# A change to a kernel

A Trainium2 kernel in raw Bass. Each change is traced through the code before it is run; then its result is given, and at the end why.

## The inputs

From the reference program:

~~~python
D_MODEL = 1024
BATCH = 1
SEQ = 256
DEPTH = 1
DEC_BATCH = 8
DEC_SEQ = 8
PAST_LEN = 1024
PAGE_SIZE = 128
HEAD_DIM = 64
NSA_HEADS = D_MODEL // 128
NSA_KV_GROUPS = 2
NSA_REP = NSA_HEADS // NSA_KV_GROUPS
CMP_BLOCK = 32
CMP_STRIDE = 16
CMP_HIDDEN = 2 * HEAD_DIM
SEL_BLOCK = 64
N_SEL = 16
WINDOW = 512
DIFF_HEADS = D_MODEL // 256
DIFF_DV = 2 * HEAD_DIM
ROT_DIM = HEAD_DIM // 4
ROPE_THETA = 500000.0
N_EXPERTS = 32
TOP_K = 4
D_FF = D_MODEL
SWIGLU_LIMIT = 7.0
SWIGLU_ALPHA = 1.702
RMS_EPS = 1e-5
Q_BLOCK = 128
SEL_Q_BLOCK = 32
EXPERT_BLOCK = 128
FORCE_BONUS = 1e4
SCALE = HEAD_DIM ** -0.5
Q_NSA_W = NSA_HEADS * HEAD_DIM
KV_NSA_W = 2 * NSA_KV_GROUPS * HEAD_DIM
GATE_NSA_W = 3 * NSA_HEADS
Q_DIFF_W = DIFF_HEADS * 2 * HEAD_DIM
V_DIFF_W = DIFF_HEADS * DIFF_DV
IN_COLS = Q_NSA_W + 3 * KV_NSA_W + GATE_NSA_W + 2 * Q_DIFF_W + V_DIFF_W + 2 * D_MODEL
kernel_name = 'nsa_diffattn_gated_moe_step'
~~~

The reference program's inputs, by name, type and shape:

~~~text
x_prompt: float32 [1, 256, 1024]
x_sample: float32 [8, 8, 1024]
cache_cmp_kv: float32 [1, 80, 128, 2, 2, 64]
cache_sel_kv: float32 [1, 80, 128, 2, 2, 64]
state_win_kv: float32 [1, 8, 512, 2, 2, 64]
cache_diff_k: float32 [1, 80, 128, 4, 2, 64]
cache_diff_v: float32 [1, 80, 128, 4, 128]
page_table: int32 [8, 8]
norm_mix: float32 [1, 1024]
w_in: float32 [1, 1024, 4888]
cmp_pe: float32 [1, 2, 32, 64]
w_cmp1: float32 [1, 2, 2048, 128]
w_cmp2: float32 [1, 2, 128, 64]
diff_lambda: float32 [1, 4, 64]
diff_subln: float32 [1, 128]
w_br_nsa: float32 [1, 512, 1024]
w_br_diff: float32 [1, 512, 1024]
w_out: float32 [1, 1024, 1024]
norm_ffn: float32 [1, 1024]
w_router: float32 [1, 1024, 32]
b_router: float32 [1, 32]
w_gate_up: float32 [1, 32, 1024, 2048]
b_gate_up: float32 [1, 32, 2048]
w_down: float32 [1, 32, 1024, 1024]
b_down: float32 [1, 32, 1024]
norm_final: float32 [1024]
~~~

## The kernel

This version passes the check below. Parts that the changes do not touch are left out, as marked.

~~~python
import numpy as np
import concourse.bass as bass
from concourse import mybir
from contextlib import ExitStack
F32 = mybir.dt.float32
BF16 = mybir.dt.bfloat16
I32 = mybir.dt.int32
U32 = mybir.dt.uint32
ALU = mybir.AluOpType
ACT = mybir.ActivationFunctionType
AX = mybir.AxisListType.X
D = 1024
KD = D // 128
SEQ = 256
NB, NT = 8, 8
NS = NB * NT
NTOK = SEQ + NS
ROWS = (128, 128, NS)
PAST, PAGE = 1024, 128
# ... lines 20 to 22 left out
HD = 64
SCALE = HD ** -0.5
EPS = 1e-5
CB, CS = 32, 16
NCP = (SEQ - CB) // CS + 1
NCC = (PAST + NT - CB) // CS + 1
SB = 64
NE, TOPK, DFF = 32, 4, 1024
LIM, ALPHA = 7.0, 1.702
LAMBDA0 = 0.8 - 0.6 * 1.0
NEG = -1e30
THETA = 500000.0
CHUNKS = ((0, 512), (512, 512), (1024, 280), (1304, 512), (1816, 512), (2328, 512),
          (2840, 512), (3352, 512), (3864, 512), (4376, 512))
P_CMP, P_SEL, P_WIN, P_GN, P_KD, P_VD, PW = 0, 256, 512, 768, 792, 1304, 1816
# ... lines 38 to 40 left out
def shape_constants():
    f = np.float32
    p = np.arange(128)
    tok = np.stack([p, 128 + p, PAST + p % NT])
    half = HD // 8
    inv = (f(THETA) ** (-np.arange(half, dtype=f) / f(half))).astype(f)
    ang = tok.astype(f)[:, :, None] * inv
# ... lines 48 to 55 stand in the diff
    a["cos"] = cos.transpose(1, 0, 2).reshape(128, -1)
    a["sin"] = sin.transpose(1, 0, 2).reshape(128, -1)
    kb, kt = np.arange(NS) // NT, np.arange(NS) % NT
    t = p % NT
    nsa = np.full((128, NB // 2, NS), NEG)
    for i in range(NB // 2):
        b = 2 * i + p // 64
        nsa[:, i] = np.where((kb[None] == b[:, None]) & (kt[None] <= t[:, None]), 0, NEG)
    a["newn"] = nsa.reshape(128, -1)
    dif = np.full((128, NB, NS), NEG)
    for b in range(NB):
        dif[:, b] = np.where((kb[None] == b) & (kt[None] <= t[:, None]), 0, NEG)
# ... lines 68 to 70 left out
    row, col = p[:, None], p[None]
    own = (row // 32 == col // 32) & (col % 32 < NT)
# ... lines 73 to 89 left out
    for group in (a, d):
        at, where = 0, {}
# ... lines 92 to 96 left out
class Steps:
    def __init__(self, eng, own, primed=()):
        self.eng, self.default, self.base, self.last = eng, own, {}, None
        self.n = {s.name: 1 for s in primed}
    def __call__(self, ins, sem=None):
        sem = sem or self.default
        self.n[sem.name] = self.n.get(sem.name, 0) + 1
        ins.then_inc(sem, 1)
        self.last = (sem, self.n[sem.name])
    def own(self):
        sem, n = self.last
        self.eng.wait_ge(sem, self.base.get(sem.name, 0) + n)
    def enter(self, i, per):
        self.start, self.per = dict(self.n), per
        self.base = {s: i * k for s, k in per.items()}
# ... lines 112 to 117 left out
        self.base, self.last = {}, None
def build(nc, io, const_a, at_a, const_b, at_b):
    ctx = ExitStack()
    with ctx:
        sem = lambda name: ctx.enter_context(nc.semaphore(name))
        arena = ctx.enter_context(nc.sbuf_tensor("arena", [128, 53200], F32))
        PS = ctx.enter_context(nc.psum_tensor("PS", [128, 8 * 512], F32))
        def at(off, *dims):
            n = int(np.prod(dims))
            v = arena[:, off:off + n]
            if len(dims) == 2:
                return v.rearrange("p (a b) -> p a b", b=dims[1])
            if len(dims) == 3:
                return v.rearrange("p (a b c) -> p a b c", b=dims[1], c=dims[2])
            if len(dims) == 4:
                return v.rearrange("p (a b c d) -> p a b c d", b=dims[1], c=dims[2], d=dims[3])
            return v
        def bank(k, n=512, off=0):
            return PS[:, 512 * k + off:512 * k + off + n]
# ... lines 137 to 143 left out
        hrows = at(18432, 3, 256)
        cmpT = at(18432, 4, 2, CS // 2, PAST // CS)
        kdT = at(18432, 4, PAST)
        xnT = at(22528, KD, NTOK)
        ropet = [at(25088 + 384 * k, 384) for k in range(4)]
# ... lines 149 to 156 stand in the diff
        winT, selT = at(31232, 2, WIN), at(32256, 2, PAST)
        proj = at(34304, 3, PW)
        onT, odT = at(39752, 4, NTOK), at(41032, 4, NTOK)
        cst = at(42312, const_a.shape[1])
        o = 42312 + const_a.shape[1]
        def alloc(*dims):
            nonlocal o
            o += int(np.prod(dims))
# ... lines 165 to 170 stand in the diff
        hid = alloc(2, 2, 126)
        kcT, vc = alloc(2, NCC), alloc(2, 128)
        pcT, w2 = alloc(2, 2, SEQ // 2), alloc(2, 64)
        gmix, sg, hb, peT = alloc(KD), alloc(1), alloc(2), alloc(CB)
        ssq, lam, lv = alloc(8), alloc(8), alloc(4)
        gates, gS = alloc(3, 24), alloc(NB // 2, 3)
        mx, nmx, sm, cf = alloc(2, 4), alloc(2, 4), alloc(4, 4), alloc(2, 4)
        dl, peraw = alloc(256), alloc(128)
        osm, onrm, odn = alloc(128), alloc(128), alloc(2, 128)
        pgs, mass, imp, dropm = alloc(NCC + 1), alloc(14, 4), alloc(14), alloc(14)
        smx, primer = alloc(8), alloc(16)
        zero = alloc(256)
        ptab = alloc(NB * NPAGE)[0:1, :].bitcast(I32)
        def const(name, *dims):
            off, n = at_a[name]
            return at(42312 + off, *(dims or (n,)))
        ident = const("ident")
# ... lines 188 to 193 left out
        def load(eng, name, dst, src, **kw):
            if name not in loaded:
                loaded[name] = [sem("load_" + name), 0]
            loaded[name][1] += 16
            eng.dma_start(dst, src, **kw).then_inc(loaded[name][0], 16)
        def arrived(eng, name):
            eng.wait_ge(loaded[name][0], loaded[name][1])
# ... lines 201 to 203 left out
        tp_full = sem("tp_full")
        tp_out = [sem("tp_out_act"), sem("tp_out_dve")]
# ... lines 206 to 209 left out
        squares = sem("squares")
        xn_stored = sem("xn_stored")
        xn_ready = sem("xn_ready")
        zeroed = sem("zeroed")
        roped = sem("roped")
# ... lines 215 to 222 stand in the diff
        def chunk_at(j):
            return {6: at(10240, KD, 512), 7: at(14336, KD, 512), 9: at(18432, KD, 512)}.get(j, wslot[CHUNK_SLOT[j]])
# ... lines 225 to 243 stand in the diff
                eng.wait_ge(sems[1], (n + 1) // 2)
        def pe_projection(pe, pairs, first, xnT=xnT):
            for n, (j0, j1) in enumerate(pairs):
                q = first + n
                for s, j in enumerate((j0, j1)):
# ... lines 249 to 274 left out
        l_tp, l_out = sem("l_tp"), [sem("l_out_act"), sem("l_out_dve")]
# ... lines 276 to 304 left out
        def sync_attention(sp, early):
# ... lines 306 to 308 left out
            def cmp_pages(i, first=False):
                for b in range(2):
                    for k in range(4):
                        for h in range(2):
# ... lines 313 to 315 left out
                            for q in range(2):
                                sp.dma_start(cmp_raw[64 * h:64 * h + 64, 4 * b + k].rearrange("p (m q d) -> p q m d", m=4, q=2)[:, q],
                                             cmp_d[bass.ds(pg, 1)].rearrange("a (p q) (m d) -> (a p) q m d", q=2, m=4)[:, q]).then_inc(cmp_in[2 * b + k // 2], 16)
            def sel_win_pages(i, first=False):
                for b in range(2):
                    for k in range(2):
                        for h in range(4):
# ... lines 323 to 325 left out
                            sp.dma_start(sel_raw[:, b, 4 * k + h], sel_d[bass.ds(pg, 1)].rearrange("a p n -> (a p) n")).then_inc(sel_in[2 * b + k], 16)
                for b in range(2):
                    sp.dma_start(win_raw[:, b], win_d[bass.ds(2 * i + b, 1)].rearrange("a (s p) n -> p (a s) n", p=128)).then_inc(win_in[b], 16)
            def dk_pages(i, b, first=False):
                for pg in range(NPAGE):
# ... lines 331 to 333 left out
                    sp.dma_start(dk_raw[:, pg], kd_d[bass.ds(page, 1)].rearrange("a p n -> (a p) n")).then_inc(dk_in[pg // 4], 16)
# ... lines 335 to 347 left out
        def pool_attention(pool, st):
            vd_d = io["cache_diff_v"][0].rearrange("n p h e -> n p (h e)")
            def values_in(i, b, first=False):
                for pg in range(NPAGE):
# ... lines 352 to 354 left out
                    pool.dma_start(dv_raw[b][pg], vd_d[bass.ds(page, 1)].rearrange("a p n -> (a p) n")).then_inc(dv_in[2 * b + pg // 4], 16)
            def queries_of(i, first=False):
                if not first:
                    past(pool, l_sc, i * 3)
                for src, dst in ((bd_raw, cur_raw), (bd_rot, cur_rot), (bd_dif, cur_dif)):
                    nc.gpsimd.tensor_copy(dst, src[:, bass.ds(2 * i, 2), :]).then_inc(l_cur, 1)
# ... lines 361 to 365 left out
            pool.wait_ge(tp_full, G_END)
# ... lines 367 to 373 left out
        def pe_attention(pe):
            out_done(pe, G_END - 1)
            with pe.Fori(0, PAIRS_OF_SEQ) as i:
                def tp(n, items, order=ident):
                    if n >= 2:
                        past(pe, l_out[n % 2], i * (L_TP // 2) + n // 2)
                    else:
                        past(pe, l_out[n % 2], i * (L_TP // 2))
                    for src, col in items:
                        r, c = src.shape[0], src.free_size()
                        last = nc.tensor.transpose(bank(n % 2)[0:c, col:col + r], src, order[0:r, 0:r])
                    last.then_inc(l_tp, 1)
                def keys_t(b):
                    for pg in range(NPAGE):
# ... lines 388 to 390 left out
                        if b == 1 and pg == 4:
                            pe.wait_ge(l_pn, i + 1)
                            nc.tensor.matmul(bank(2)[:, 0:NCC], const("rsum"), pn, start=True, stop=True).then_inc(l_grp, 1)
# ... lines 394 to 478 left out
                for br, n, j0 in ((1, NPAGE, 0), (2, WIN // PAGE, J_WIN), (0, 0, 0)):
                    raw = sel_raw if br == 1 else win_raw
                    for j in range(n + 1):
                        for b in range(2):
                            for g in range(2):
# ... lines 484 to 488 left out
                                elif br:
                                    base = (P_SEL if br == 1 else P_WIN) + 128 + 64 * g
# ... lines 491 to 502 left out
        def l_evac(eng, st, i, n, which, copy):
# ... lines 504 to 517 left out
            elif n < 8 or G_KD[1] <= n < G_KD[1] + 8:
# ... lines 519 to 525 left out
                st(copy(kdT[:, :, 128 * pg:128 * pg + 128], s4), l_out[which])
            elif G_P <= n < G_P + 3:
                if n < G_P + 2:
                    past(eng, l_pv, i * 3 + 1)
                j = {0: 0, 1: 4, 2: J_WIN}[n - G_P]
                st(copy(ptl[:, j:j + 4, :], s4), l_out[which])
            elif n == G_P + 3:
# ... lines 533 to 543 stand in the diff
                    s = src[:, 128 * b:128 * b + 128].rearrange("p (h x) -> p h x", h=4)[:, :, 0:NT]
                    st(nc.vector.tensor_scalar(d, s, sg, None, ALU.mult), l_out[which] if b else None)
            else:
                b = 0 if n < G_PD[1] else 1
                k = n - G_PD[b]
                past(eng, l_pv, i * 3 + 2 * b)
                if k < 2:
                    st(copy(ptl[:, 4 * k:4 * k + 4, :], s4), l_out[which])
                else:
                    st(copy(ptl[0:NS, J_NEW, :], src[0:NS, 0:128]), l_out[which])
        pn = alloc(NCC)
# ... lines 555 to 557 left out
        def act_attention(act, st):
            copy = lambda d, s: nc.scalar.activation(d, s, ACT.Copy)
            before, st = st, Steps(act, l_act, primed)
            with act.Fori(0, PAIRS_OF_SEQ) as i:
# ... lines 562 to 573 left out
                for c in range(2):
                    ins = nc.scalar.activation(hid[:, c], bank(2)[:, 4 * NCC * c:4 * NCC * (c + 1)].rearrange("p (g n) -> p g n", g=2),
# ... lines 576 to 593 left out
        def dve_attention(dve, st):
# ... lines 595 to 597 left out
            with dve.Fori(0, PAIRS_OF_SEQ) as i:
# ... lines 599 to 610 left out
                def dif_norm(b):
                    st(V.reciprocal(lcf[:, 3 + b:4 + b], lsum[:, 3 + b:4 + b]))
                    past(dve, l_pv, i * 3 + 1 + 2 * b)
                    st.own()
                    st(V.tensor_scalar(onrm, pv_dif, lcf[:, 3 + b:4 + b], None, ALU.mult), l_pv_out)
                    st(V.memset(lcf[:, 7:8], 0.0), l_on)
                    dve.wait_ge(l_join, i * 2 + b + 1)
                    st(V.tensor_copy(osq[:, b], joined), l_osq)
# ... lines 619 to 703 left out
        br_n, br_d = at(10240, 4, D), at(14336, 4, D)
# ... lines 705 to 777 left out
        def block_weights(eng, e, s, u):
            role, j = s // 4, s % 4
            dst, arrival = wring[role][:, 2 * j:2 * j + 2, :], e_in[s]
            if role < 2:
                src = wgu[e, :, 2 * j:2 * j + 2, D * role:D * role + D]
            else:
                src = wdn[e, :, j // 2, 2 * (j % 2):2 * (j % 2) + 2, :]
                if u:
                    dst, arrival = wdown2[j], e2_in[j]
            if not isinstance(e, int):
                src = src.rearrange("a p k n -> (a p) k n")
            eng.dma_start(dst, src).then_inc(arrival, 16)
        GATE_UP, DOWN = range(8), range(8, 12)
        def sync_merge(sp):
            def gate_chunk(j):
                c0, w = CHUNKS[j]
                sp.dma_start(chunk_at(j), w_in[:, :, c0:c0 + w]).then_inc(w_arrived[CHUNK_SLOT[j]], 16)
# ... lines 795 to 799 left out
            load(sp, "xn5", xnT5.rearrange("p k n -> p (k n)"), xn_dram)
# ... lines 801 to 803 left out
            past(sp, l_out[1], PAIRS_OF_SEQ * L_TP // 2)
            load(sp, "late", cstb, io["const_b"])
            load(sp, "late", gffn, io["norm_ffn"].rearrange("a (p k) -> p (a k)", k=KD))
            load(sp, "late", wr, io["w_router"][0].rearrange("(p k) e -> p k e", k=KD))
            load(sp, "late", rb, io["b_router"].to_broadcast([128, NE]))
            load(sp, "late", nfin, io["norm_final"].rearrange("(a n) -> a n", a=1).to_broadcast([128, D]))
            for s in range(3):
# ... lines 811 to 817 stand in the diff
                load(sp, "late", x5[0:ROWS[t], t, :], x_rows[t])
            load(sp, "wout", w_out, io["w_out"][0].rearrange("(k p) n -> p k n", p=128))
            sp.wait_ge(br_full, 5)
            for s in GATE_UP:
# ... lines 822 to 851 left out
        def pool_moe(pool, st):
# ... lines 853 to 855 left out
            def bias_rows(u, b):
                G.tensor_copy(bsel[u][0:96], b.to_broadcast([96, BS])).then_inc(bias_row[u], 1)
# ... lines 858 to 866 left out
        def pe_merge(pe):
            def tp(n, items):
                if n >= 2:
                    pe.wait_ge(m_out[n % 2], n // 2)
                for src, col in items:
                    r, c = src.shape[0], src.free_size()
                    last = nc.tensor.transpose(bank(n % 2)[0:c, col:col + r], src, ident[0:r, 0:r])
                last.then_inc(m_tp, 1)
# ... lines 875 to 925 left out
            mask = lambda t: msk16[0:ROWS[t], NE * t:NE * t + NE]
# ... lines 927 to 936 left out
            nc.tensor.matmul(bank(4)[:, 0:NE], nb[0:NE], dispatch_const("before")[0:NE], start=True, stop=True)
# ... lines 938 to 1026 left out
            def last_pair(i):
# ... lines 1028 to 1036 left out
                nc.tensor.transpose(bank(0)[:, 0:128], hg[:, 0:128], ident).then_inc(x_tp, 1)
# ... lines 1038 to 1060 left out
        def act_merge(act, st):
# ... lines 1062 to 1095 left out
            def picked_out(p):
                act.wait_ge(pick_full, p + 1)
                past(act, x_tp, p)
                for h in range(2):
                    A(hg[:, 512 * h:512 * h + 512], bank(h), ACT.Copy).then_inc(hg_ready, 1)
# ... lines 1101 to 1105 left out
            with act.Fori(0, more + NE // 2) as i:
                for u in range(2):
                    act.wait_ge(g1_ready, i * 2 + (u + 1))
                    A(sg1, g1, ACT.Sigmoid, scale=ALPHA).then_inc(sg_ready, 1)
# ... lines 1110 to 1113 left out
                    A(aT[u], bank(1 + 2 * u).rearrange("p (k n) -> p k n", k=4), ACT.Copy).then_inc(a_out, 1)
                    past(act, yb_full, i * 2 + (u + 1))
                    A(ypair[64 * u:64 * u + 64, 0:512], bank(6 + u)[0:64], ACT.Copy)
                    A(ypair[64 * u:64 * u + 64, 512:D], bank(6 + u)[64:128], ACT.Copy).then_inc(y_ready, 1)
# ... lines 1118 to 1121 left out
            def root(t):
                r = ROWS[t]
                act.wait_ge(var8, t + 1)
                st(A(ssf[0:r, 3 + t:4 + t], ssf[0:r, 3 + t:4 + t], ACT.Sqrt), root8)
# ... lines 1126 to 1128 left out
        def dve_merge(dve, st):
# ... lines 1130 to 1215 left out
            def steps_over(out, src, ge):
                cmp = ALU.is_ge if ge else ALU.is_gt
# ... lines 1218 to 1338 left out
        def _(sp):
            def store(dst, src):
                nonlocal n_stored
                n_stored += 16
                sp.dma_start(dst, src).then_inc(stored, 16)
            def load_chunk(j):
                c0, w, slot = *CHUNKS[j], CHUNK_SLOT[j]
                sp.dma_start(chunk_at(j)[:, :, 0:w], w_in[:, :, c0:c0 + w]).then_inc(w_arrived[slot], 16)
# ... lines 1347 to 1360 left out
            sp.dma_start(xn_dram, xnT.rearrange("p k n -> p (k n)")).then_inc(xn_stored, 16)
# ... lines 1362 to 1370 left out
            sp.wait_ge(gates_ready, 1)
# ... lines 1372 to 1394 left out
            for b in range(NB):
                for h in range(8):
                    load(sp, "gS", gS[64 * (b % 2) + 8 * h:64 * (b % 2) + 8 * h + 8, b // 2, :],
                         gate_dram[NT * b:NT * b + NT, 3 * h:3 * h + 3])
            sync_attention(sp, False)
        @block.gpsimd
        def _(pool):
            st = Steps(pool, pool_own)
            for v in (bd_raw, bd_rot, bd_dif, proj[64:128, 2], qraw[64:128, 2], qrot[64:128, 2], qdif[64:128, 2]):
                st(nc.gpsimd.memset(v, 0.0))
                st.own()
            nc.gpsimd.memset(zero, 0.0).then_inc(zeroed, 1)
# ... lines 1407 to 1412 stand in the diff
            def tp(n, items):
                if n >= 2:
                    pe.wait_ge(tp_out[n % 2], n // 2)
                for src, col in items:
                    r, c = src.shape[0], src.free_size()
                    last = nc.tensor.transpose(bank(n % 2)[0:c, col:col + r], src, ident[0:r, 0:r])
                last.then_inc(tp_full, 1)
            arrived(pe, "const")
# ... lines 1421 to 1429 left out
            for n, (t, what) in enumerate(qk_groups):
# ... lines 1431 to 1434 left out
                pe.wait_ge(roped, {"raw": 0, "rot": 1, "dif": 4, "kd": 5, "kc": 3}[what])
                src = {"raw": qraw[0:r, t], "rot": qrot[0:r, t], "dif": qdif[0:r, t], "kd": proj[0:r, t, P_KD:P_KD + 512]}
                if what == "kc":
                    cols = [P_SEL, P_WIN] + ([P_CMP, P_CMP + 128] if t < 2 else [])
                    tp(G_QK + n, [(proj[0:r, t, c:c + 128], r * k) for k, c in enumerate(cols)])
                else:
                    tp(G_QK + n, [(src[what][:, 128 * k:128 * k + 128], r * k) for k in range(4)])
# ... lines 1442 to 1486 stand in the diff
                    for k, rows in enumerate((pcT[:, c, 0, l:l + CS // 2 * (NCP - 1) + 1:CS // 2],
                                              pcT[:, c, 1, l:l + CS // 2 * (NCP - 1) + 1:CS // 2],
                                              peT[:, c * (CB // 2) + l:c * (CB // 2) + l + 1])):
                        last = nc.tensor.matmul(bank(7)[32 * k:32 * k + rows.free_size(), 128 * c:128 * c + 128], rows, w1[:, c, l, :],
                                                start=(l == 0), stop=(l == CB // 2 - 1))
                last.then_inc(ph_full, 1)
            def hidden_t():
                pe.wait_ge(ph_out, 1)
                for c in range(2):
                    for k, n in ((0, NCP), (1, NCP), (2, 1)):
                        col = 256 + 48 * c + 16 * k
                        last = nc.tensor.transpose(bank(7)[:, col:col + n], hrows[0:n, k, 128 * c:128 * c + 128],
                                                   ident[0:n, 0:n])
                last.then_inc(ph_full, 1)
            def compressed():
                pe.wait_ge(ph_out, 2)
                for g in range(2):
                    nc.tensor.matmul(bank(7)[64 * g:64 * g + 64, 352:352 + NCP], w2[:, 0, :], hid[:, 0, g, 0:NCP], start=True, stop=True)
                for g in range(2):
# ... lines 1506 to 1513 stand in the diff
                    arrived(pe, "w1")
# ... lines 1515 to 1534 stand in the diff
                j = PAIRS[q][s]
                eng.wait_ge(pj_full, 5 * (q % 3) + 2 * s + which + 1)
                place(copy, st, j, which, bank(proj_bank(q, 2 * s + which)), 128, which)
            eng.wait_ge(pj_full, 5 * (q % 3) + 5)
            place(copy, st, PAIRS[q][which], 2, bank(proj_bank(q, 4))[64 * which:64 * which + 64], 64, which)
        def place(copy, st, j, t, src, r, which):
            w = CHUNKS[j][1]
            src = src[:, 0:w]
            if j == 0:
                dst = qraw[0:r, t].rearrange("p (r g d) -> p r g d", r=4, g=2)
                src = src.rearrange("p (g r d) -> p r g d", r=4, g=2)
            elif j == 3:
                dst = qdif[0:r, t]
            else:
                off = {1: P_CMP, 2: P_WIN, 4: P_KD, 5: P_VD}[j]
                dst = proj[0:r, t, off:off + w]
            st(copy(dst, src), pj_out[which])
        def qk_out(st, n, which, copy):
# ... lines 1553 to 1577 left out
            for k, (d, s) in enumerate(parts):
                st(copy(d, s), tp_out[which] if k == len(parts) - 1 else None)
        def prompt_evac(eng, st, u, which, copy):
            if u >= 2:
                eng.wait_ge(pv_full, u - 1)
            for j in range(unit_groups(u)):
                g = G_UNIT[u] + j
# ... lines 1585 to 1601 stand in the diff
            copy = lambda d, s: nc.scalar.activation(d, s, ACT.Copy)
            def root(v):
                n = st.n.get("root_ready", 0) + 1
                act.wait_ge(var_ready, n)
                st(nc.scalar.activation(v, v, ACT.Sqrt), root_ready)
            for t in range(3):
                arrived(act, f"x{t}")
                st(nc.scalar.activation(at(31232 + 1024 * t, 1024)[0:ROWS[t]], xin[0:ROWS[t], t, :], ACT.Square,
                                        accum_out=ssq[0:ROWS[t], t:t + 1]), squares)
            arrived(act, "const")
            for n in (0, 2, 4):
                t, r = n // 2, ROWS[n // 2]
                root(ssq[0:r, 3 + t:4 + t])
                act.wait_ge(tp_full, n + 1)
                for k in range(4):
                    st(nc.scalar.activation(xnT[:, k, 128 * t:128 * t + r], bank(0)[:, r * k:r * k + r], ACT.Copy,
                                            scale=gmix[:, k:k + 1]), tp_out[0] if k == 3 else None)
            act.wait_ge(pool_own, 7)
            for q in range(3):
                projection_out(act, st, q, 0, copy)
                if q == 1:
                    act.wait_ge(pj_out[0], 6)
                    act.wait_ge(pj_out[1], 6)
                    nc.scalar.activation(gates, proj[:, :, P_GN:P_GN + 24], ACT.Sigmoid).then_inc(gates_ready, 1)
            act.wait_ge(tp_full, G_PE + 1)
            st(copy(peT, bank(0)[:, 0:CB]), tp_out[0])
            for n in range(15):
                if (G_QK + n) % 2 == 0:
                    act.wait_ge(tp_full, G_QK + n + 1)
                    qk_out(st, n, 0, copy)
            act.wait_ge(lam_sums, 1)
            nc.scalar.activation(lam[:, 2:4], lam[:, 0:2], ACT.Exp).then_inc(lam_exp, 1)
            def compress():
                act.wait_ge(ph_full, 3)
                hT = bank(7)[:, 256:352].rearrange("p (c k n) -> p c k n", c=2, n=16)
                st(copy(hb, hT[:, :, 2, 0]))
                st.own()
                for c in range(2):
                    last = nc.scalar.activation(hid[:, c, :, 0:NCP], hT[:, c, 0:2, 0:NCP], ACT.Gelu_apprx_tanh, bias=hb[:, c:c + 1])
                st(last, ph_out)
# ... lines 1642 to 1673 stand in the diff
            st = Steps(dve, dve_own)
            V = nc.vector
            def rstd(dst, src, n):
                st(V.tensor_scalar(dst, src, 1.0 / n, EPS, ALU.mult, ALU.add), var_ready)
                dve.wait_ge(root_ready, st.n["var_ready"])
                st(V.reciprocal(dst, dst))
                st.own()
            for t in range(3):
                r = ROWS[t]
                dve.wait_ge(squares, t + 1)
                rstd(ssq[0:r, 3 + t:4 + t], ssq[0:r, t:t + 1], D)
# ... lines 1685 to 1690 left out
                dve.wait_ge(tp_full, n + 1)
# ... lines 1692 to 1701 left out
            copy = V.tensor_copy
# ... lines 1703 to 1729 left out
            rope(heads(proj[:, :, P_KD:P_KD + 512]), heads(proj[:, :, P_KD:P_KD + 512]), 8)
            for n in range(15):
                if (G_QK + n) % 2 == 1:
                    dve.wait_ge(tp_full, G_QK + n + 1)
                    qk_out(st, n, 1, copy)
            dve.wait_ge(lam_exp, 1)
            st(V.tensor_tensor(lam[:, 4:5], lam[:, 3:4], lam[:, 2:3], ALU.subtract))
            st.own()
            st(V.tensor_scalar(lam[:, 4:5], lam[:, 4:5], LAMBDA0, None, ALU.subtract))
            st(V.memset(lv[:, 0:2], 1.0))
# ... lines 1740 to 1765 stand in the diff
                    st(V.tensor_tensor(c, c, lv, ALU.mult))
                else:
                    br = {"cmp": 0, "sel": 1, "win": 2}[kind]
                    st(V.tensor_tensor(c, c, gates[:, t, 12 * g:12 * g + 12].rearrange("p (r b) -> p r b", b=3)[:, :, br], ALU.mult))
                    if kind == "cmp":
# ... lines 1771 to 1815 stand in the diff
        'w_br_diff', 'w_out', 'norm_ffn', 'w_router', 'b_router', 'w_gate_up', 'b_gate_up', 'w_down', 'b_down',
        'norm_final']
_OUTS = [('y_prompt', (1, SEQ, D)), ('y_sample', (NB, NT, D)),
         ('new_cmp_kv_prompt', (1, 1, SEQ, 2, 2, HD)), ('new_cmp_kv_sample', (1, NB, NT, 2, 2, HD)),
         ('new_sel_kv_prompt', (1, 1, SEQ, 2, 2, HD)), ('new_sel_kv_sample', (1, NB, NT, 2, 2, HD)),
         ('new_win_kv_prompt', (1, 1, WIN, 2, 2, HD)), ('new_win_kv_sample', (1, NB, WIN, 2, 2, HD)),
         ('new_diff_k_prompt', (1, 1, SEQ, 4, 2, HD)), ('new_diff_k_sample', (1, NB, NT, 4, 2, HD)),
         ('new_diff_v_prompt', (1, 1, SEQ, 4, 128)), ('new_diff_v_sample', (1, NB, NT, 4, 128))]
def kernel(**inputs):
# ... lines 1825 to 1830 left out
    arrays, io = {}, {}
    for name in _INS:
        a = _np.ascontiguousarray(inputs[name])
        arrays["in_" + name] = a
        io[name] = nc.dram_tensor("in_" + name, a.shape, _mybir.dt.from_np(a.dtype), kind="ExternalInput").ap()
    for name, a in (("const_a", const_a), ("const_b", const_b)):
        arrays["in_" + name] = a
        io[name] = nc.dram_tensor("in_" + name, a.shape, _mybir.dt.from_np(a.dtype), kind="ExternalInput").ap()
    for name, shape in _OUTS:
        io[name] = nc.dram_tensor("out_" + name, shape, F32, kind="ExternalOutput").ap()
# ... lines 1841 to 1843 left out
~~~

## The check

Each version is built for the chip and then run in the instruction-level simulator with its race detector on. The run must end, and the outputs must be finite and agree with the reference within bounds. A version can fail by a data race, a semaphore race, a deadlock, NaN or inf, wrong values, a read of memory that it has not written, or a refusal by the build. The simulator fills memory that was never written with NaN and refuses most reads of bytes that still belong to an earlier tile.

## Change 1, to the kernel above

~~~diff
--- before.py
+++ after.py
@@ -48,8 +48,7 @@
     cos, sin = np.cos(ang).astype(f), np.sin(ang).astype(f)
     a = {}
     a["ident"] = np.eye(128)
-    k = np.arange(SEQ)
-    a["causal"] = np.where(k[None, None] <= tok[:2, :, None], 0, NEG).transpose(1, 0, 2).reshape(128, -1)
+    a["tri"] = np.where(p[None] <= p[:, None], 0, NEG)
     ends = np.arange(NCP) * CS + CB - 1
     a["cmpm"] = np.where(ends[None, None] <= tok[:2, :, None], 0, NEG).transpose(1, 0, 2).reshape(128, -1)
     a["cmpv"] = (tok[:2] >= CB - 1).T
@@ -149,8 +148,8 @@
         ebuf = at(22528, 2048)
         ptb = at(24576, 2048)
         qraw, qrot, qdif = (at(26624 + 1536 * k, 3, 512) for k in range(3))
-        ons, ods = at(19456, 2, 512), at(20480, 2, 4, 128)
-        pvt = at(21504, 512)
+        probs = [at(o1, 1024) for o1 in (22528, 23552, 19456)]
+        ods, osq2 = at(20480, 2, 512), at(21504, 1024)
         cmp_raw = at(14336, NPAGE, 512)
         dk_raw = at(26624, NPAGE, 512)
         qTraw, qTrot, qTd = (at(31232 + 1024 * k, 4, SEQ) for k in range(3))
@@ -165,6 +164,7 @@
             assert o <= 53200, o
             return at(o - int(np.prod(dims)), *dims)
         cmat = alloc(128)
+        ident16, seen16, cmpm16 = (alloc(n // 2).bitcast(BF16) for n in (128, 256, 32))
         bd_raw, bd_rot, bd_dif = alloc(NB, 64), alloc(NB, 64), alloc(NB, 128)
         cur_raw, cur_rot, cur_dif = alloc(2, 64), alloc(2, 64), alloc(2, 128)
         ksT, kwT, kdnT = alloc(NTOK), alloc(NTOK), alloc(4, NTOK)
@@ -215,8 +215,8 @@
         gates_ready = sem("gates_ready")
         lam_sums, lam_exp, lam_done = sem("lam_sums"), sem("lam_exp"), sem("lam_done")
         ph_full, ph_out, pkv_full, pkv_out = (sem(n) for n in ("ph_full", "ph_out", "pkv_full", "pkv_out"))
-        s_full, s_read, nmx_ready, e_ready = (sem(n) for n in ("s_full", "s_read", "nmx_ready", "e_ready"))
-        pv_full, pv_read = sem("pv_full"), sem("pv_read")
+        s_full, nmx_ready, e_ready, p_ready = (sem(n) for n in ("s_full", "nmx_ready", "e_ready", "p_ready"))
+        pv_full, nsa_out, dif_out, masks_ready = sem("pv_full"), sem("nsa_out"), sem("dif_out"), sem("masks_ready")
         od_ready = sem("od_ready")
         CHUNK_SLOT = (0, 1, 2, 3, 0, 1, 2, 3, 0, 1)
         CHUNK_USE = (1, 1, 1, 1, 2, 2, 2, 2, 3, 3)
@@ -225,19 +225,26 @@
         PAIRS = tuple((2 * q, 2 * q + 1) for q in range(5))
         def proj_bank(q, slot):
             return (2, 3, 5, 6, 4 if q % 2 == 0 else 7)[slot]
-        UNITS = [(kind, t, g) for t in range(2) for kind in ("sel", "win", "cmp", "dif") for g in range(2)]
+        UNITS = [(kind, t, g) for t, kinds in enumerate((("sel", "dif", "win", "cmp"), ("dif", "sel", "win", "cmp"))) for kind in kinds for g in range(2)]
+        NSA_LAST, DIF_LAST = [UNITS.index(("cmp", t, 1)) for t in range(2)], [UNITS.index(("dif", t, 1)) for t in range(2)]
         def unit_keys(u):
             kind, t, _ = UNITS[u]
             return NCP if kind == "cmp" else 128 * (t + 1)
         def unit_groups(u):
             kind, t, _ = UNITS[u]
-            return 1 if kind == "cmp" else t + 1
+            return 1 if kind in ("cmp", "dif") else t + 1
+        def unit_scores(u):
+            kind, t, _ = UNITS[u]
+            b0 = 512 * (2 + 2 * (u % 2))
+            return PS[:, b0:b0 + (1024 if kind == "dif" or t and kind != "cmp" else 512)].rearrange("p (m k) -> p m k", m=4)[:, :, 0:unit_keys(u)]
+        def unit_probs(u):
+            return probs[u % 3][:, 0:4 * unit_keys(u)].rearrange("p (m k) -> p m k", m=4)
         qk_groups = [(t, what) for t in range(3) for what in ("raw", "rot", "dif", "kd", "kc")]
         G_PE = 6
         G_QK = G_PE + 1
         G_UNIT = [G_QK + len(qk_groups) + sum(unit_groups(v) for v in range(u)) for u in range(len(UNITS) + 1)]
         G_OUT = G_UNIT[-1]
-        G_END = G_OUT + 4
+        G_END = G_OUT + 2
         def out_done(eng, n, sems=tp_out):
             eng.wait_ge(sems[0], n // 2 + 1)
             if n >= 1:
@@ -533,11 +540,11 @@
                 st(copy(ptl[0:NS, J_NEW:J_NEW + 2, :], s4[0:NS, 0:2]))
                 st(copy(ptl[0:NCC, J_NEW + 2, :], s4[0:NCC, 2]), l_out[which])
             elif n == G_O:
-                for par in range(2):
+                for g in range(2):
                     for b in range(2):
-                        d = onT[64 * par:64 * par + 64, :, bass.ds(i * 16 + (SEQ + NT * b), NT)]
-                        s = src[64 * par:64 * par + 64, 64 * b:64 * b + 64].rearrange("p (k r t) -> p k r t", r=2, t=NT)[:, :, par]
-                        st(copy(d, s), l_out[which] if par and b else None)
+                        d = onT[64 * g:64 * g + 64, :, bass.ds(i * 16 + (SEQ + NT * b), NT)]
+                        s = src[64 * g:64 * g + 64, 64 * b + 32 * g:64 * b + 32 * g + 32].rearrange("p (r t) -> p r t", t=NT)
+                        st(copy(d, s), l_out[which] if g and b else None)
             elif n == G_OD:
                 for b in range(2):
                     d = odT[:, :, bass.ds(i * 16 + (SEQ + NT * b), NT)]
@@ -811,7 +818,8 @@
                 load(sp, "bias", b32[32 * s:32 * s + 32, 0:2 * D], io["b_gate_up"][0])
                 load(sp, "bias", b32[32 * s:32 * s + 32, 2 * D:3 * D], io["b_down"][0])
             sp.wait_ge(pj_full, 20)
-            load(sp, "br", br_n, io["w_br_nsa"][0].rearrange("(k p) n -> p k n", p=128))
+            for g in range(2):
+                load(sp, "br", br_n[64 * g:64 * g + 64], io["w_br_nsa"][0].rearrange("(g r d) n -> g d r n", g=2, r=4)[g])
             load(sp, "br", br_d, io["w_br_diff"][0].rearrange("(k p) n -> p k n", p=128))
             sp.wait_ge(pj_full, 25)
             for t in range(3):
@@ -1407,6 +1415,11 @@
             for k, s in enumerate(primed):
                 nc.gpsimd.memset(primer[:, k:k + 1], 0.0).then_inc(s, 1)
             pool.wait_ge(zeroed, 1)
+            nc.gpsimd.memset(seen16[:, 0:128], 0.0).then_inc(masks_ready, 1)
+            arrived(pool, "const")
+            nc.gpsimd.tensor_copy(ident16, ident).then_inc(masks_ready, 1)
+            nc.gpsimd.tensor_copy(seen16[:, 128:256], const("tri")).then_inc(masks_ready, 1)
+            nc.gpsimd.tensor_copy(cmpm16[:, 0:2 * NCP], const("cmpm")).then_inc(masks_ready, 1)
             pool_attention(pool, st)
         @block.tensor
         def _(pe):
@@ -1442,45 +1455,49 @@
             def scores(u):
                 kind, t, g = UNITS[u]
                 if u >= 2:
-                    pe.wait_ge(s_read, u - 1)
-                nk = unit_keys(u)
-                b0 = 512 * (2 + 2 * (u % 2))
+                    pe.wait_ge(e_ready, u - 1)
+                nk, out = unit_keys(u), unit_scores(u)
+                mask = cmpm16[:, NCP * t:NCP * t + NCP] if kind == "cmp" else seen16[:, 256 - nk:256]
                 for m in range(4):
-                    out = PS[:, b0 + 256 * m:b0 + 256 * m + nk]
                     if kind == "dif":
                         h, c = 2 * g + m % 2, m // 2
                         q, k = qTd[64 * c:64 * c + 64, h], kdnT[64 * c:64 * c + 64, h, 0:nk]
                     else:
                         q = (qTraw if kind == "cmp" else qTrot)[64 * g:64 * g + 64, m]
                         k = {"sel": ksT, "win": kwT, "cmp": kcT.rearrange("p b n -> p (b n)")}[kind][64 * g:64 * g + 64, 0:nk]
-                    last = nc.tensor.matmul(out, q[:, 128 * t:128 * t + 128], k, start=True, stop=True)
+                    nc.tensor.matmul(out[:, m], q[:, 128 * t:128 * t + 128], k, start=True, stop=False)
+                    last = nc.tensor.matmul(out[:, m], ident16, mask, start=False, stop=True)
                 last.then_inc(s_full, 1)
             def probs_t(u):
-                nk, e0 = unit_keys(u), 1024 * (u % 2)
-                pe.wait_ge(e_ready, u + 1)
-                for j in range(unit_groups(u)):
-                    w = min(128, nk)
-                    tp(G_UNIT[u] + j, [(ebuf[:, e0 + m * nk + 128 * j:e0 + m * nk + 128 * j + w], 128 * m) for m in range(4)])
+                p = unit_probs(u)
+                pe.wait_ge(p_ready, u + 1)
+                if UNITS[u][0] == "dif":
+                    tp(G_UNIT[u], [(p[:, h, 128 * j:128 * j + 128], 256 * j + 128 * h) for j in range(UNITS[u][1] + 1) for h in range(2)])
+                else:
+                    w = min(128, unit_keys(u))
+                    for j in range(unit_groups(u)):
+                        tp(G_UNIT[u] + j, [(p[:, m, 128 * j:128 * j + w], 128 * m) for m in range(4)])
             def values(u):
                 kind, t, g = UNITS[u]
                 out_done(pe, G_UNIT[u + 1] - 1)
-                if u >= 2:
-                    pe.wait_ge(pv_read, u - 1)
-                ng, dv = unit_groups(u), 128 if kind == "dif" else 64
-                rows = NCP if kind == "cmp" else 128
-                for m in range(4):
-                    for j in range(ng):
-                        p0 = 1024 * (u % 2) + 512 * j + 128 * m
-                        if kind == "cmp":
-                            v = vc[0:NCP, 0, 64 * g:64 * g + 64]
-                        elif kind == "dif":
-                            h = 2 * g + m % 2
-                            v = proj[:, j, P_VD + 128 * h:P_VD + 128 * h + 128]
-                        else:
-                            base = (P_SEL if kind == "sel" else P_WIN) + 128 + 64 * g
-                            v = proj[:, j, base:base + 64]
-                        last = nc.tensor.matmul(bank(6 + u % 2)[:, dv * m:dv * m + dv], ptb[0:rows, p0:p0 + 128], v,
-                                                start=(j == 0), stop=(j == ng - 1))
+                p0 = 1024 * (u % 2)
+                if kind == "dif":
+                    if t and g == 0:
+                        pe.wait_ge(dif_out, 1)
+                    for h in range(2):
+                        for j in range(t + 1):
+                            head, c0 = 2 * g + h, p0 + 256 * j + 128 * h
+                            last = nc.tensor.matmul(bank(7)[:, 128 * head:128 * head + 128], ptb[:, c0:c0 + 128],
+                                                    proj[:, j, P_VD + 128 * head:P_VD + 128 * head + 128], start=(j == 0), stop=(j == t))
+                else:
+                    if t and kind == "sel" and g == 0:
+                        pe.wait_ge(nsa_out, 1)
+                    for j in range(unit_groups(u)):
+                        base = (P_SEL if kind == "sel" else P_WIN) + 128 + 64 * g
+                        v = vc[0:NCP, 0, 64 * g:64 * g + 64] if kind == "cmp" else proj[:, j, base:base + 64]
+                        rows = min(128, unit_keys(u))
+                        last = nc.tensor.matmul(bank(6)[64 * g:64 * g + 64], v, ptb[0:rows, p0 + 512 * j:p0 + 512 * j + 512],
+                                                start=(kind == "sel" and j == 0), stop=(kind == "cmp"))
                 last.then_inc(pv_full, 1)
             def hidden(c):
                 for l in range(CB // 2):
@@ -1506,8 +1523,9 @@
                     last = nc.tensor.matmul(bank(7)[0:NCP, 368 + 64 * g:432 + 64 * g], hid[:, 1, g, 0:NCP], w2[:, 1, :], start=True, stop=True)
                 last.then_inc(pkv_full, 1)
             out_done(pe, G_QK + 14)
+            pe.wait_ge(masks_ready, 4)
             n = len(UNITS)
-            for s in range(n + 2):
+            for s in range(n + 3):
                 if s < n:
                     scores(s)
                 if s == 0:
@@ -1515,20 +1533,20 @@
                     hidden(0)
                 if s == 3:
                     compressed()
-                if 1 <= s <= n:
-                    probs_t(s - 1)
+                if 2 <= s <= n + 1:
+                    probs_t(s - 2)
                 if s == 1:
                     hidden(1)
                 if s == 3:
                     pe.wait_ge(pkv_out, 1)
-                if s >= 2:
-                    values(s - 2)
+                if s == n + 2:
+                    pe.wait_ge(od_ready, 1)
+                    for t in range(2):
+                        tp(G_OUT + t, [(ods[:, t, 128 * k:128 * k + 128], 128 * k) for k in range(4)])
+                if s >= 3:
+                    values(s - 3)
                 if s == 2:
                     hidden_t()
-            pe.wait_ge(od_ready, 1)
-            for t in range(2):
-                tp(G_OUT + 2 * t, [(ons[:, t, 128 * k:128 * k + 128], 128 * k) for k in range(4)])
-                tp(G_OUT + 2 * t + 1, [(ods[:, t, k, :], 128 * k) for k in range(4)])
             pe_attention(pe)
         def projection_out(eng, st, q, which, copy):
             for s in range(2):
@@ -1585,17 +1603,14 @@
                 if g % 2 == which:
                     eng.wait_ge(tp_full, g + 1)
                     rows = min(128, unit_keys(u))
+                    w = 256 * (UNITS[u][1] + 1) if UNITS[u][0] == "dif" else 512
                     p0 = 1024 * (u % 2) + 512 * j
-                    st(copy(ptb[0:rows, p0:p0 + 512], bank(g % 2)[0:rows, :]), tp_out[which])
-        def prompt_out(st, g, t, k, which):
-            src = bank(g % 2).rearrange("p (k n) -> p k n", k=4)
-            dst = (onT if k == 0 else odT)[:, :, 128 * t:128 * t + 128]
-            if k == 0:
-                ins = nc.scalar.activation(dst, src, ACT.Copy) if which == 0 else nc.vector.tensor_copy(dst, src)
-            else:
-                ins = (nc.scalar.activation(dst, src, ACT.Copy, scale=sg) if which == 0
-                       else nc.vector.tensor_scalar(dst, src, sg, None, ALU.mult))
-            st(ins, tp_out[which])
+                    st(copy(ptb[0:rows, p0:p0 + w], bank(g % 2)[0:rows, 0:w]), tp_out[which])
+        def prompt_out(st, t, which):
+            src = bank((G_OUT + t) % 2).rearrange("p (k n) -> p k n", k=4)
+            dst = odT[:, :, 128 * t:128 * t + 128]
+            st(nc.scalar.activation(dst, src, ACT.Copy, scale=sg) if which == 0
+               else nc.vector.tensor_scalar(dst, src, sg, None, ALU.mult), tp_out[which])
         @block.scalar
         def _(act):
             st = Steps(act, act_own)
@@ -1642,32 +1657,40 @@
                 act.wait_ge(pkv_full, 1)
                 st(copy(kcT.rearrange("p b n -> p (b n)")[:, 0:NCP], bank(7)[:, 352:352 + NCP]))
                 st(copy(vc[0:NCP, 0, :], bank(7)[0:NCP, 368:496]), pkv_out)
+            def exps(u):
+                s, p = unit_scores(u), unit_probs(u)
+                act.wait_ge(nmx_ready, u + 1)
+                if u >= 3:
+                    act.wait_ge(tp_full, G_UNIT[u - 2])
+                if u >= 4:
+                    act.wait_ge(p_ready, u - 3)
+                for m in range(4):
+                    st(nc.scalar.activation(p[:, m], s[:, m], ACT.Exp, bias=nmx[:, u % 2, m:m + 1], scale=SCALE,
+                                            accum_out=sm[:, u % 4, m:m + 1]), e_ready if m == 3 else None)
+            act.wait_ge(xn_stored, 16)
             n = len(UNITS)
-            for s in range(n + 1):
+            for s in range(n + 3):
                 if s == 2:
                     act.wait_ge(ph_full, 2)
                     for k, rows in ((0, NCP), (1, NCP), (2, 1)):
                         st(copy(hrows[0:rows, k], bank(7)[32 * k:32 * k + rows, 0:256]), ph_out if k == 2 else None)
                 if s == 3:
                     compress()
-                if s >= 1:
-                    prompt_evac(act, st, s - 1, 0, copy)
                 if s < n:
-                    nk, e0 = unit_keys(s), 1024 * (s % 2)
-                    act.wait_ge(nmx_ready, s + 1)
-                    if s >= 4:
-                        act.wait_ge(pv_read, s - 3)
-                    for m in range(4):
-                        e = ebuf[:, e0 + m * nk:e0 + (m + 1) * nk]
-                        st(nc.scalar.activation(e, e, ACT.Exp, bias=nmx[:, s % 2, m:m + 1], scale=SCALE,
-                                                accum_out=sm[:, s % 4, m:m + 1]), e_ready if m == 3 else None)
-            root(ssq)
-            for t in range(2):
-                for k in range(2):
-                    g = G_OUT + 2 * t + k
-                    if g % 2 == 0:
-                        act.wait_ge(tp_full, g + 1)
-                        prompt_out(st, g, t, k, 0)
+                    exps(s)
+                if 2 <= s <= n + 1:
+                    prompt_evac(act, st, s - 2, 0, copy)
+                if s - 3 == DIF_LAST[1]:
+                    root(ssq)
+                if s == n + 2:
+                    for t in range(2):
+                        if (G_OUT + t) % 2 == 0:
+                            act.wait_ge(tp_full, G_OUT + t + 1)
+                            prompt_out(st, t, 0)
+                if s - 3 in NSA_LAST:
+                    t = NSA_LAST.index(s - 3)
+                    act.wait_ge(pv_full, s - 2)
+                    st(copy(onT[:, :, 128 * t:128 * t + 128], bank(6).rearrange("p (k n) -> p k n", k=4)), nsa_out)
             act_attention(act, st)
         @block.vector
         def _(dve):
@@ -1740,26 +1763,17 @@
             st.own()
             st(V.tensor_copy(lv[:, 2:4], lam[:, 4:5].to_broadcast([128, 2])))
             st(V.scalar_tensor_tensor(cmat, const("c1"), lam[:, 4:5], const("c0"), ALU.mult, ALU.add), lam_done)
-            def masked(u):
-                kind, t, g = UNITS[u]
-                nk, e0, b0 = unit_keys(u), 1024 * (u % 2), 512 * (2 + 2 * (u % 2))
+            def maxima(u):
                 dve.wait_ge(s_full, u + 1)
-                if u >= 2:
-                    dve.wait_ge(tp_full, G_UNIT[u - 1])
-                m = (const("cmpm", 2, NCP) if kind == "cmp" else const("causal", 2, SEQ))[:, t, 0:nk]
-                e = ebuf[:, e0:e0 + 4 * nk].rearrange("p (m k) -> p m k", m=4)
-                s = PS[:, b0:b0 + 1024].rearrange("p (m k) -> p m k", m=4)[:, :, 0:nk]
-                st(V.tensor_tensor(e, s, m.unsqueeze(1).to_broadcast([128, 4, nk]), ALU.add), s_read)
-                st.own()
-                st(V.reduce_max(mx[:, u % 2], e, AX))
+                st(V.reduce_max(mx[:, u % 2], unit_scores(u), AX))
                 st.own()
                 if u >= 2:
                     dve.wait_ge(e_ready, u - 1)
                 st(V.tensor_scalar(nmx[:, u % 2], mx[:, u % 2], -SCALE, None, ALU.mult), nmx_ready)
-            def combine(u):
+            def weigh(u):
                 kind, t, g = UNITS[u]
-                c = cf[:, u % 2]
-                dve.wait_ge(pv_full, u + 1)
+                c, p = cf[:, u % 2], unit_probs(u)
+                dve.wait_ge(e_ready, u + 1)
                 st(V.reciprocal(c, sm[:, u % 4]))
                 st.own()
                 if kind == "dif":
@@ -1771,45 +1785,39 @@
                         st.own()
                         st(V.tensor_scalar(c, c, const("cmpv")[:, t:t + 1], None, ALU.mult))
                 st.own()
+                st(V.tensor_tensor(p, p, c.unsqueeze(2).to_broadcast([128, 4, unit_keys(u)]), ALU.mult), None if kind == "dif" else p_ready)
                 if kind == "dif":
-                    pv = bank(6 + u % 2).rearrange("p (m e) -> p m e", m=4)
-                    tm = pvt.rearrange("p (m e) -> p m e", m=4)
-                    st(V.tensor_tensor(tm, pv, c.unsqueeze(2).to_broadcast([128, 4, 128]), ALU.mult), pv_read)
                     st.own()
-                    st(V.tensor_tensor(ods[:, t, 2 * g:2 * g + 2, :], tm[:, 0:2], tm[:, 2:4], ALU.add))
-                else:
-                    pv = bank(6 + u % 2)[:, 0:256].rearrange("p (m e) -> p m e", m=4)
-                    dst = ons[:, t, 256 * g:256 * g + 256].rearrange("p (m e) -> p m e", m=4)
-                    out = dst if kind == "sel" else pvt[:, 0:256].rearrange("p (m e) -> p m e", m=4)
-                    st(V.tensor_tensor(out, pv, c.unsqueeze(2).to_broadcast([128, 4, 64]), ALU.mult), pv_read)
-                    if kind != "sel":
+                    st(V.tensor_tensor(p[:, 0:2], p[:, 0:2], p[:, 2:4], ALU.add), p_ready)
+            def dif_norm():
+                st(V.tensor_tensor(osq2, ods.rearrange("p t e -> p (t e)"), ods.rearrange("p t e -> p (t e)"), ALU.mult))
+                st.own()
+                st(V.reduce_sum(ssq, osq2.rearrange("p (a e) -> p a e", e=128), AX))
+                st.own()
+                rstd(ssq, ssq, 128)
+                o8 = ods.rearrange("p t (h e) -> p (t h) e", e=128)
+                st(V.tensor_tensor(o8, o8, ssq.unsqueeze(2).to_broadcast([128, 8, 128]), ALU.mult), od_ready)
+            dve.wait_ge(gates_ready, 1)
+            n = len(UNITS)
+            for s in range(n + 3):
+                if 1 <= s <= n:
+                    weigh(s - 1)
+                if s < n:
+                    maxima(s)
+                if 2 <= s <= n + 1:
+                    prompt_evac(dve, st, s - 2, 1, copy)
+                if s - 3 in DIF_LAST:
+                    t = DIF_LAST.index(s - 3)
+                    dve.wait_ge(pv_full, s - 2)
+                    st(copy(ods[:, t], bank(7)), dif_out)
+                    if t:
                         st.own()
-                        st(V.tensor_tensor(dst, dst, out, ALU.add))
-                st.own()
-            dve.wait_ge(gates_ready, 1)
-            dve.wait_ge(xn_stored, 16)
-            n = len(UNITS)
-            for s in range(n + 2):
-                if s < n:
-                    masked(s)
-                if 1 <= s <= n:
-                    prompt_evac(dve, st, s - 1, 1, copy)
-                if s >= 2:
-                    combine(s - 2)
-            sq = at(24576, 1024)
-            st(V.tensor_tensor(sq, ods.rearrange("p t h e -> p (t h e)"), ods.rearrange("p t h e -> p (t h e)"), ALU.mult))
-            st.own()
-            st(V.reduce_sum(ssq, sq.rearrange("p (a e) -> p a e", e=128), AX))
-            st.own()
-            rstd(ssq, ssq, 128)
-            o8 = ods.rearrange("p t h e -> p (t h) e")
-            st(V.tensor_tensor(o8, o8, ssq.unsqueeze(2).to_broadcast([128, 8, 128]), ALU.mult), od_ready)
-            for t in range(2):
-                for k in range(2):
-                    g = G_OUT + 2 * t + k
-                    if g % 2 == 1:
-                        dve.wait_ge(tp_full, g + 1)
-                        prompt_out(st, g, t, k, 1)
+                        dif_norm()
+                if s == n + 2:
+                    for t in range(2):
+                        if (G_OUT + t) % 2 == 1:
+                            dve.wait_ge(tp_full, G_OUT + t + 1)
+                            prompt_out(st, t, 1)
             dve_attention(dve, st)
 _INS = ['x_prompt', 'x_sample', 'cache_cmp_kv', 'cache_sel_kv', 'state_win_kv', 'cache_diff_k', 'cache_diff_v',
         'page_table', 'norm_mix', 'w_in', 'cmp_pe', 'w_cmp1', 'w_cmp2', 'diff_lambda', 'diff_subln', 'w_br_nsa',
~~~

### Trace

1. Inventory.
- Constants: "causal" (512 columns) becomes "tri" (128).
- Arena: `probs` gets three 1024-word buffers at 22528, 23552 and 19456. `ods` is at 20480 and `osq2` at 21504; `ons` and `pvt` go. `ident16`, `seen16` and `cmpm16` are allocated.
- Semaphores: `s_read` and `pv_read` go; `p_ready`, `nsa_out`, `dif_out` and `masks_ready` come.
- Units are reordered, dif has one transpose group, and `G_END` is `G_OUT + 2`.
- `G_O` evacuation and the `br_n` load use a (group, d) row layout.
- Pool builds masks. PE adds masks by matmul, transposes weighted probabilities and accumulates NSA in bank 6 and dif in bank 7. ACT and DVE loops move one stage.

2. Space: constants fall by 384 words and allocations grow by 64+128+16 = 208, so the top falls. The bf16 views hold 128, 256 and 32 elements; `cmpm16` uses 30. Its t=1 slice starts 30 bytes in, which is 2-byte aligned.

3. Masks. Is anything read unwritten? Pool zeros `seen16[:, 0:128]`, waits for "const", and copies ident, tri and cmpm, with four increments. `pe.wait_ge(masks_ready, 4)` needs all four, so Q7 skew does not matter. For nk=128, `seen16[:, 256-nk:256]` is tri; for nk=256 it is zeros then tri. Both match causality. Zero times about -1e30 stays finite. A fully masked cmp row has equal scores, so exp gives 1, and `cmpv` removes it.

4. Do the score starts erase one another? For t=0 sel, four 128-column regions share bank 2. Each m issues start=True and then its mask with start=False before the next m, so a later clear meets only finished sums. For dif, m=0,1 (rows 0-63) use the first bank and m=2,3 (rows 64-127) the second, with a full-height mask matmul between. Within one unit, no two half-height row tiles meet in a bank.

5. Bank 6. Units are 0,1 sel; 2,3 dif; 4,5 win; 6,7 cmp; 8,9 dif; 10,11 sel; 12,13 win; 14,15 cmp. Only sel j=0 starts. Group 0 owns quadrants 0-1 and group 1 quadrants 2-3, so the second start spares the first group. Interleaved dif goes to bank 7. The PSUM page's rule that clearing is per bank and quadrant supports this. Values(10), at s=13, waits `nsa_out` 1, set by ACT at s=10 after `pv_full` 8.

6. Bank 7. The compression work ends with `pkv_out`, waited at s=3; dif values(2) comes at s=5. Each head finishes before the next start. DVE copies at s=6 after `pv_full` 4, and values(8), at s=11, waits `dif_out` 1. The second copy precedes `od_ready`.

7. Probability slots. exps(3) reuses slot 0 and waits `tp_full` `G_UNIT[1]`, so unit 0 is transposed. exps(4) reuses `sm` slot 0 and waits `p_ready` 1, after weigh(0). exps(15) waits `G_UNIT[13]`, the end of unit 12. Each unit raises `p_ready` once: dif's first multiply uses the default semaphore, then own(), then the add. With m%2 as head and m//2 as component, adding 0:2 and 2:4 is the lambda difference.

8. DVE loses `wait_ge(xn_stored, 16)`. Can it overwrite xnT (22528 to 25088) during the store? Its first write to `probs` waits `e_ready`, which follows ACT's own `xn_stored` wait. Its ptb write waits `tp_full`, which follows `p_ready`. The chain holds. Slot 19456 starts above hrows' end, 19200; `osq2` ends at 22528.

9. Groups. G_QK=7, first unit group 22; t=0 adds 8 and t=1 adds 2+4+4+2=12, so G_OUT=42 and G_END=44. `out_done(43)` asks 22 from each side, matching 22 even and 22 odd groups. Dif at t=1 fills 512 columns: 256j+128h ends at 512.

10. Deadlock, first trips. At s=0 PE scores(0), DVE maxima(0), ACT exps(0). At s=1 weigh(0). At s=2 probs_t(0) and its evacuation. At s=3 PE waits `ph_out` 2; ACT runs compress before exps(3), fed by hidden_t at s=2. Then `pkv_out` and values(0).

11. A middle trip and the last. At s=12 DVE takes `pv_full` 10 and asks for a root. ACT reaches `root(ssq)` after exps(12) and evac(10), whose inputs DVE gave earlier. At s=18 PE waits `od_ready`, set from s=12, transposes groups 42 and 43, then runs values(15). ACT evacuates 42, DVE 43, and ACT waits `pv_full` 16. No cycle appears.

12. PSUM tail. PE never waits `nsa_out` 2, and ACT's last bank 6 read follows its `tp_out` increment. In pe_attention, transpose n=2 waits `l_out[0]` of group 0, an ACT instruction behind that read in a strict FIFO. A bank 6 write after that is covered; the first such line is left out.

13. SBUF tail. `pool.wait_ge(tp_full, G_END)` used to imply every values() had finished. Now values(15) follows the last transposes and still reads ptb from 25600 to 26112. A Pool write there would be unordered. The addresses of `dv_raw` and the following Pool lines are left out, so this stays a possibility. The printed `queries_of` writes only `cur_*`, which prompt values do not read.

14. Output layout. Values write bank 6 row 64g+d, column 128m+q; onT is [64g+d, m, token]. `(g r d) n -> g d r n` puts weight row 256g+64r+d at br_n[64g+d, r]. These agree. For samples, old code took column head*8+t at half head%2; new code takes 64b+32g+8r+t at half g. That works if both halves carry each head's result; the lines filling `osm` are left out. The old parity selection over eight-row head blocks suggests duplication.

15. Legality. Pool touches only SBUF, the mask operands are both bf16, outputs are fp32 and at most 512 columns, and DVE reads one PSUM tensor. The in-place multiply uses identical patterns.

16. Weighing. No certain fault appears. The riskiest new access is values(15) reading ptb after `tp_full` has reached G_END, which no printed Pool write overlaps. The riskiest printed reuse, bank 6 for t=1, closes with `pe.wait_ge(nsa_out, 1)`. The forecast is a pass, with a race at the hand-over as the main alternative.

Verdict before the run: it passes the check (chance of passing: 77 in 100).

### Result

The version passed the check. It also gave the right result on a Trainium2 chip.

## Why change 1 passed

A near version failed with a data race:

~~~text
PsumBankConflict: PSUM bank conflict (core 0): PE WRITE(PS) and the earlier PE WRITE(PS) both use PSUM bank 2, partitions 0-31, and nothing orders them: the earlier instruction is PE instruction #342 and engine PE is only synchronized with PE instructions through #235. PSUM collision: two Tensor Engine matmuls from different row tiles (stationary operands at SBUF partitions 0 and 64, tiling mode 64x128) write the same PSUM bank quadrant (partitions 0-127 and 0-127) without ordering. The PE array runs different row tiles of one tiling mode concurrently; on trn2 this is NRT error 1004 (PSUM_COLLISION) at 4 or more fp32 columns per matmul and silently wrong sums at 1-2 columns.
[cut]
~~~

From that version to this one:

~~~diff
--- before.py
+++ after.py
@@ -237,5 +237,5 @@
             kind, t, _ = UNITS[u]
             b0 = 512 * (2 + 2 * (u % 2))
-            return PS[:, b0:b0 + (1024 if t and kind != "cmp" else 512)].rearrange("p (m k) -> p m k", m=4)[:, :, 0:unit_keys(u)]
+            return PS[:, b0:b0 + (1024 if kind == "dif" or t and kind != "cmp" else 512)].rearrange("p (m k) -> p m k", m=4)[:, :, 0:unit_keys(u)]
         def unit_probs(u):
             return probs[u % 3][:, 0:4 * unit_keys(u)].rearrange("p (m k) -> p m k", m=4)
~~~

The easiest place to break was the dif score tile at t=0. In `scores`, `c = m // 2` makes m=0,1 read `qTd` from partition 0 and m=2,3 from partition 64, two row tiles. With 128 keys, all four regions would fit in 512 columns, one bank. `1024 if kind == "dif" or t and kind != "cmp" else 512` gives each m 256 columns instead. The partition-0 pair stays in the first bank and the partition-64 pair goes to the next.

The near version lacked `kind == "dif" or`. Its t=0 dif units put all four m in one bank, bank 2 for the first such unit. The message names exactly that: bank 2, stationary operands at partitions 0 and 64, mode 64x128. The likely pair is a score matmul of m=0 or 1 against one of m=2 or 3 in unit 2; the message does not name the m. A mask matmul with `ident16` stood between them there too, and the checker did not count it as ordering.

The rule is in the message and the PSUM page: different row tiles of one tiling mode may not write one bank and quadrant unordered. The old code had a fixed `256 * m` step, which kept the same split.

The trace in hindsight. Step 4 decided it: "m=0,1 (rows 0-63) use the first bank and m=2,3 (rows 64-127) the second" recounts correctly at 256 columns per m. Its added "full-height mask matmul between" is true but did not count as order for the checker, since the near version had it and failed. Steps 12, 13 and 14 rested partly on left-out lines, and 14 guessed that both halves of `osm` carry each head. The pass settles for the checker that no unordered Pool write meets the last `ptb` read; the correct outputs, in the simulator and on the chip, support the sample layout.

To carry over. When a change packs several half-height matmul outputs more tightly in PSUM, list for each one its stationary start partition and its bank, at the smallest size too. Outputs of different row tiles of one tiling mode must not share a bank and quadrant unordered, and a full-height matmul issued between them did not count as order in this check.
